# A change to a kernel

A Trainium2 kernel in raw Bass. Each change is traced through the code before it is run; then its result is given, and at the end why.

## The inputs

From the reference program:

~~~python
D_MODEL = 1024
BATCH = 1
SEQ = 256
DEPTH = 1
PLE_DIM = 256
DIFF_HEADS = 4
DIFF_HEAD_DIM = 64
DIFF_WIDTH = DIFF_HEADS * 2 * DIFF_HEAD_DIM
MOBA_HEADS = 8
MOBA_HEAD_DIM = 64
MOBA_WIDTH = MOBA_HEADS * MOBA_HEAD_DIM
MOBA_BLOCK = 256
MOBA_TOPK = 3
ROT_DIM = 16
ROPE_THETA = 500000.0
Q_CHUNK = 128
N_BRANCHES = 2
IN_COLS = 4 * DIFF_WIDTH + 4 * MOBA_WIDTH + N_BRANCHES * D_MODEL
EPS = 1e-6
SUBLN_EPS = 1e-5
D_MIX = D_MODEL
HEAD_DIM = 64
NSA_HEADS = 8
NSA_KV_HEADS = 2
NSA_WIDTH = NSA_HEADS * HEAD_DIM
KV_W = NSA_KV_HEADS * HEAD_DIM
CONV_GROUPS = 8
CONV_WIDTH = D_MIX - NSA_WIDTH
CONV_K = 3
CMP_BLK = 32
CMP_STRIDE = 16
SEL_BLK = 64
SEL_TOPN = 8
WINDOW = 512
Q_BLK = 64
FORCE_SCORE = 1e4
REL_BUCKETS = 32
REL_MAX_DIST = 128
PEER_HEADS = 8
PEER_NKEYS = 128
PEER_EXPERTS = PEER_NKEYS * PEER_NKEYS
PEER_QDIM = 128
PEER_TOPK = 16
PEER_CHUNK = 128
IN_COLS_2 = sum(IN_SIZES)
SPLIT_POINTS = tuple(int(v) for v in np.cumsum(IN_SIZES)[:-1])
def setup_inputs(seed=0):
    out = dict(first_inputs(seed))
    for name, value in second_inputs(seed + 1).items():
        if name != "x":
            out[name + "_2"] = value
    return out
def setup_inputs(seed=0):
    import zlib
    import numpy as np
    out = dict(_drawn_inputs(seed))
    spreads = {}
    factors = {'norm_g': 4.678,
     'lambda_k1': 6.171,
     'lambda_q2': 6.301,
     'lambda_k2': 2.765,
     'subln_g': 8.0,
     'ln_ffn_g_2': 4.019,
     'cmp_pe_k_2': 8.0,
     'cmp_pe_v_2': 3.416,
     'norm_attn_g_2': 4.507,
     'norm_conv_g_2': 4.831}
    for name, (base, spread) in spreads.items():
        noise = np.random.default_rng([zlib.crc32(name.encode()), seed]).standard_normal(out[name].shape)
        drawn = base * np.exp(spread * noise) if base else spread * noise
        out[name] = __import__('jax').numpy.asarray(drawn.astype(out[name].dtype))
    for name, factor in factors.items():
        out[name] = (out[name] * factor).astype(out[name].dtype)
    return out
~~~

## The kernel

This version passes the check below. Parts that the changes do not touch are left out, as marked.

~~~python
from contextlib import ExitStack
import numpy as np
import concourse.bass as bass
from concourse import mybir
F32 = mybir.dt.float32
F32R = mybir.dt.float32r
BF16 = mybir.dt.bfloat16
U32 = mybir.dt.uint32
ALU = mybir.AluOpType
ACT = mybir.ActivationFunctionType
AX = mybir.AxisListType.X
P = 128
T = 256
TT = T // P
D = 1024
KC = D // P
# ... lines 17 to 36 left out
TRI = P + T
FILL1 = [f"{n}{b}" for n, k in (("dg", 4), ("mg", 4), ("ga", 8), ("gb", 8)) for b in range(k)]
FILL2 = [f"{n}{b}" for b in range(4) for n in ("cb", "cc", "ch")]
FIRST1 = [f"{n}{b}" for n in ("dq", "dk") for b in range(4)] + ["dv"] \
    + [f"{n}{b}" for n in ("mq", "mk") for b in range(4)] + ["mv"]
FIRST2 = [f"nq{b}" for b in range(4)] + ["kc", "vc", "ks", "kw", "nv", "gt"]
# ... lines 43 to 52 stand in the diff
    for p in range(8):
        steps += [("soft", p), ("proj", fill.pop(0))] + [("subh", p - 5)] * (p >= 5) + [("proj", fill.pop(0))]
        steps += [("mod", mod.pop(0)) for _ in range(2)]
        steps.append(("turn", p))
        if p + 2 < 8:
            steps.append(("scores", p + 2))
        steps += [("proj", fill.pop(0))]
        steps.append(("pv", p))
        if p == 4:
            steps.append(("subln",))
    steps += [("subh", 3), ("ple",), ("merge",), ("out1",), ("gate",)]
    steps += [("norm", 1), ("bias", 0), ("norm", 2), ("bias", 1)]
    steps += [("proj", n) for n in FIRST2]
    steps += [("scores", 8), ("gates",), ("scores", 9), ("cmpk",), ("cmpv",)]
    fill = list(FILL2)
    steps += [("proj", fill.pop(0)), ("cmpk1",), ("cmpv1",), ("proj", fill.pop(0)), ("cmps",)]
    steps += [("soft", 8), ("proj", fill.pop(0)), ("cmpt",)]
    for p in range(8, 16):
        steps.append(("turn", p))
        if p + 2 < 16:
            steps.append(("scores", p + 2))
        if p == 15:
            steps += [("mod", 47), ("mix", 0)]
        if p + 1 < 16:
            steps += [("soft", p + 1), ("proj", fill.pop(0)), ("mod", 32 + p)]
        if p in (10, 12):
            steps.append(("proj", fill.pop(0)))
        if p in (9, 11, 13, 14):
            steps.append(("conv", (p - 8) // 2))
        if p % 2 == 1:
            steps.append(("pv", p))
    steps += [("mix", 1), ("out2",), ("norm", 3), ("wq",), ("route",)]
    assert not mod and not fill
    order = []
    for s in steps:
# ... lines 88 to 91 left out
STEPS, SLOTS = plan()
NSLOT = len(SLOTS)
SLOT_AT = {}
for _n, (_s, _i) in enumerate(SLOTS):
    SLOT_AT.setdefault(_s, _n)
SPLIT = {_n: _k for _k, _n in enumerate(n for n, (s, _) in enumerate(SLOTS) if s[0] not in ("ple", "cmpk", "cmpv"))}
# ... lines 98 to 112 left out
NPAR = _at
# ... lines 114 to 120 left out
def block_program(nc, x_t, p_t, params, consts, weights, c_rows, mods, w2k, w2v, pe, keys, u_t, v_rows, final_rows,
                  bias_dram, g_dram, out_t):
    with ExitStack() as ctx:
        def sb(name, shape, dt=F32):
            return ctx.enter_context(nc.sbuf_tensor(name, shape, dt))
        def sem(name):
            return ctx.enter_context(nc.semaphore(name))
        psum = ctx.enter_context(nc.psum_tensor("psum", [P, 8, 512], F32))
        arena = sb("arena", [P, P, T])
        ring = sb("ring", [P, RING, D])
        xres = sb("xres", [P, KC, T])
        w_hi = sb("w_hi", [P, 4, HSLOT], F32R)
        w_lo = sb("w_lo", [P, 4, HSLOT], F32R)
        h_hi = sb("h_hi", [P, KC, T], F32R)
        h_lo = sb("h_lo", [P, KC, T], F32R)
        s_sb = sb("s_sb", [P, TT * 2 * HEADS * NKEYS])
        par = sb("par", [P, NPAR])
        ident = sb("ident", [P, P])
        iota = sb("iota", [P, P])
        ones = sb("ones", [P, P])
        valid = sb("valid", [P, TT])
        mod = sb("mod", [P, 48])
# ... lines 143 to 145 left out
        small = sb("small", [P, 64])
# ... lines 147 to 160 left out
        QK, RAW, DV, MV, SIL, SIG, OT = 0, 16, 32, 36, 40, 48, 64
# ... lines 162 to 218 left out
        def y_bank(i, b):
            return psum[:, 2 + 2 * i + b, :]
# ... lines 221 to 223 left out
            return arena[:, (KCW, VCW)[which]:(KCW, VCW)[which] + 3, :]
        def abuf(n):
            return psum[:, n % 2, 0:T]
        def vbuf(n):
            return psum[:, 2 + n % 4, 0:T]
# ... lines 229 to 235 stand in the diff
        peer_in = sem("peer_in")
        slot_in = [sem(f"slot_in{i}") for i in range(RING)]
        const_set = sem("const_set")
        zero_set = sem("zero_set")
        cact_ready = sem("cact_ready")
# ... lines 241 to 243 left out
        a_done = sem("a_done")
        a_read = sem("a_read")
        v_done = sem("v_done")
# ... lines 247 to 254 left out
        half_used = sem("half_used")
# ... lines 256 to 264 left out
        h_ready = sem("h_ready")
# ... lines 266 to 358 left out
        AT = {s: n for n, s in enumerate(a_order)}
        rope_blocks = [n for n in FIRST1 if n[1] in "qk" and n[0] in "dm"]
        VT = {s: n for n, s in enumerate(v_order)}
# ... lines 362 to 384 left out
        for k in range(NSPLIT):
            s, i = SLOTS[SLOT_OF_SPLIT[k]]
            if s[0] == "merge":
                half_free[k, 0] = v_done, VT[s + (2 * i,)] + 1
                half_free[k, 1] = v_done, VT[s + (2 * i + 1,)] + 1
                continue
            last = i == SLOTS_OF.get(s[-1], 1) - 1 or s[0] != "proj"
            n_half += 1
            half_free[k, 0] = half_used, n_half
            if not last:
                n_half += 1
                half_free[k, 1] = half_used, n_half
            elif s[0] in ("wq", "gate"):
                half_free[k, 1] = a_done, filled(*s, i)
            elif s[0] in ("out1", "out2"):
                half_free[k, 1] = v_done, VT[s + (i,)] + 1
            elif s[1] in ("dv", "mv"):
                half_free[k, 1] = v_done, VT[s + (3,)] + 1
            elif s[1] in ROWS:
                half_free[k, 1] = a_done, filled(*s, TT - 1)
            else:
                half_free[k, 1] = a_done, filled(*s)
        NHALF = n_half
        first_wq = SPLIT[SLOT_AT[("wq",)]]
        first_2 = SPLIT[SLOT_AT[("proj", "nq0")]]
        WIDE = ("merge", "out1", "gate", "out2", "wq")
        def ahead(s):
            if s[0] == "soft":
                later = [x for x in STEPS[STEPS.index(s):] if x[0] == "proj"]
                return ahead(later[0]) if later else -1
            if s == ("scores", 9):
                return SPLIT[SLOT_AT[("proj", "cb0")]]
            if s == ("proj", "gt"):
                return SPLIT[SLOT_AT[s]]
# ... lines 419 to 425 stand in the diff
        def ahead_in(s, job):
            return min(SPLIT[SLOT_AT[s]] + job + 1, first_2 - 1 if s[0] == "gate" else NSPLIT - 1)
        block = ctx.enter_context(nc.Block())
        @block.sync
        def _(sp):
            def load_slot(n):
                if n >= RING:
                    if n - RING in SPLIT:
                        k = SPLIT[n - RING]
                        sp.wait_ge(lo0_done, k + 1)
                        sp.wait_ge(lo1_done, k + 1)
                    else:
# ... lines 438 to 446 stand in the diff
                sp.dma_start(dst, consts[:, CST[name][0]:CST[name][1]]).then_inc(small_in, 16)
            sp.dma_start(rel_c[0:33, :], consts[0:33, CST["rev"][0]:CST["fwd"][1]]).then_inc(small_in, 16)
            sp.dma_start(blk(PTOK, 2), p_t).then_inc(small_in, 16)
            sp.dma_start(c_act, c_rows).then_inc(small_in, 16)
            for n in range(2, RING):
                load_slot(n)
            first2 = SLOT_AT[("proj", "nq0")]
            for n in range(RING, NSLOT):
                if n == first2:
                    sp.wait_ge(x_ready, KC)
                    sp.dma_start(w2s[:, 0, :], w2k).then_inc(cmp_in, 16)
                    sp.dma_start(w2s[:, 1, :], w2v).then_inc(cmp_in, 16)
                    for w in range(2):
                        sp.dma_start(win_of(w)[:, 2, :], pe[w]).then_inc(cmp_in, 16)
                load_slot(n)
            def load_tile(src, base, s, n, waits):
                for who, value in waits:
                    sp.wait_ge(who, value)
                sp.dma_start(ring[:, (base + s) % RING, :], src[n]).then_inc(slot_in[(base + s) % RING], 16)
# ... lines 466 to 469 left out
            with sp.Fori(1, spill_from // RING) as it:
# ... lines 471 to 473 left out
            with sp.Fori(spill_from // RING, (spill_from + QUADS) // RING) as it:
                for s in range(RING):
                    n = it * RING + s
                    load_tile(u_t, NSLOT, s, n, ((lo1_done, NSPLIT + n - RING + 1),))
                    if s % 2:
                        sp.wait_ge(g_read, n - spill_from + 1)
                        at = (it * 2 + s // 2 - spill_from // 2) * (8 * GRP)
                        sp.dma_start(g_dram[:, :, bass.ds(at, 8 * GRP)],
# ... lines 482 to 490 left out
            sp.wait_ge(y_done, 16)
            sp.dma_start(final_row, final_rows).then_inc(final_row_in, 16)
            load_v(32, P)
            for k in range(4):
                sp.wait_ge(out_ready, k + 1)
                sp.dma_start(out_t[k // 2][:, half_of(k % 2)], x_rows[:, k // 2, half_of(k % 2)]).then_inc(stored, 16)
            sp.wait_ge(stored, 16 * 4)
        @block.tensor
        def _(pe_):
# ... lines 500 to 503 left out
            def take_a(n):
# ... lines 505 to 507 left out
            def take_v(n):
# ... lines 509 to 511 left out
            def mm(out, lhs, rhs, start, stop, **kw):
                return nc.tensor.matmul(out, lhs, rhs, start=start, stop=stop, **kw)
            def sum_squares(n, sq, chunks, ready):
# ... lines 515 to 518 left out
                last.then_inc(a_done, 1)
            def add_square(k, c):
                if k == 1:
                    if c == 0:
                        pe_.wait_ge(pt_done, 8)
                    out = psum[:, 6, 0:T]
                else:
                    n = AT[("norm", 3, "ssq")]
                    out = take_a(n) if c == 0 else abuf(n)
                pe_.wait_ge(squared, NORM_BASE[k] + c + 1)
                return mm(out, ones[:, :], blk(SQ + c), c == 0, c == KC - 1)
            def projection(n, slot, chunks, width, rhs, ready, take, done):
                w = slot_ready(slot)
                out = take(n)
                for c in range(chunks):
                    ready(c)
                    last = mm(out, w[:, width + c * P:width + c * P + P], rhs[:, c, :], c == 0, c == chunks - 1)
                last.then_inc(done, 1)
            def split_mms(out, half, at, rhs, first, last):
                w1, w0 = w_hi[:, half, at:at + P], w_lo[:, half, at:at + P]
                mm(out, w1, rhs[0], first, False)
                mm(out, w1, rhs[1], False, False)
                return mm(out, w0, rhs[0], False, last)
            def half_ready(k, b, low=None):
                pe_.wait_ge(hi_done, 2 * k + b + 1)
                who, value = low or ((lo0_done, lo1_done)[b], k + 1)
                pe_.wait_ge(who, value)
                return (2 * k + b) % 4
            def split_projection(n, k, ready, take=take_a, done=a_done):
                out = take(n)
                for b in range(2):
                    half = half_ready(k, b)
                    for c4 in range(4):
                        c = 4 * b + c4
# ... lines 553 to 564 stand in the diff
                if kind == "small":
                    pe_.wait_ge(small_in, 16 * 10)
                    rel = par[0:33, PAR["rel"][0]:PAR["rel"][1]]
                    for n in range(CMP_N + 8):
                        at = TRI - 16 * (n - 8) - 31 + 272
                        last = mm(psum[:, 7, n * HEADS:(n + 1) * HEADS], rel_c[0:33, at:at + P], rel, True, True)
                    last.then_inc(rel_done, 1)
                elif kind == "bias":
                    rel = par[0:33, PAR["rel"][0]:PAR["rel"][1]]
                    for hd in range(4 * s[1], 4 * s[1] + 4):
                        n = VT[("bias_row", hd)]
                        take_v(n)
                        lhs = rel[:, hd:hd + 1].to_broadcast([33, P])
                        mm(psum[:, 2 + n % 4, 0:TRI], lhs, rel_c[0:33, 0:TRI], True, True).then_inc(v_done, 1)
                elif kind == "norm":
                    k = s[1]
                    pe_.wait_ge(const_set, 1)
                    if k in (0, 2):
                        sum_squares(AT[s + ("ssq",)], blk(SQ, 8), KC,
                                    lambda c, k=k: pe_.wait_ge(squared, NORM_BASE[k] + c + 1))
                    else:
                        for c in (6, 7):
                            last = add_square(k, c)
                        last.then_inc(ssq1_done if k == 1 else a_done, 1)
                elif kind == "proj" and s[1] in ROWS:
                    while pending:
                        rope_turn(pending.pop(0))
                    jobs, width, cols = ROWS[s[1]]
                    k0, slots = SPLIT[SLOT_AT[s]], SLOTS_OF.get(s[1], 1)
                    take, at, done = (take_v, VT, v_done) if jobs == 4 else (take_a, AT, a_done)
                    pe_.wait_ge(h_ready, 8 if jobs == 4 else 16)
                    out = [take(at[s + (j,)]) for j in range(jobs)]
                    each = HSLOT // width
                    for x in range(2 * slots):
                        half = half_ready(k0 + x // 2, x % 2)
                        for j in range(jobs):
                            i, col = (j // 2, (j % 2) * T) if jobs == 4 else (j, 0)
                            for y in range(each):
# ... lines 603 to 606 left out
                                mm(o, h_hi[:, c, t], w_hi[:, half, w], c == 0, False)
                                mm(o, h_lo[:, c, t], w_hi[:, half, w], False, False)
                                last = mm(o, h_hi[:, c, t], w_lo[:, half, w], False, end)
                            if x == 2 * slots - 1:
                                last.then_inc(done, 1)
                        if x < 2 * slots - 1:
# ... lines 613 to 619 stand in the diff
                            rope_turn(pending.pop(0))
                elif kind == "gates":
                    pe_.wait_ge(a_read, filled("proj", "gt"))
                    out = take_a(AT[s])
                    for i in range(TT):
                        last = nc.tensor.transpose(out[:, P * i:P * i + P], blk(GT)[:, P * i:P * i + P], ident[:, :])
                    last.then_inc(a_done, 1)
                elif kind == "scores":
                    p = s[1]
                    while pending:
                        rope_turn(pending.pop(0))
                    if p < 8:
                        pe_.wait_ge(rope_done, 16)
                        pe_.wait_ge(v_read, VT[("proj", "mv", 3)] + 1)
                        base = QK if p < 4 else QK + 8
                        b = p % 4
                        q, k = blk(base + b), blk(base + 4 + b)
                    else:
                        pe_.wait_ge(a_read, filled("proj", "kw"))
                        pe_.wait_ge(v_read, VT[("bias_row", 7)] + 1)
# ... lines 640 to 643 left out
                    for m in range(2):
                        r = slice(DH * m, DH * m + DH)
                        mm(out[:, m, 0:P], q[r, 0:P], k[r, 0:P], True, True)
                        last = mm(out[:, m, P:TRI], q[r, P:T], k[r, :], True, True)
# ... lines 648 to 660 left out
                elif kind == "pv":
                    p = s[1]
                    pe_.wait_ge(pt_done, p + 1 if p < 8 else p + 2)
                    if p < 8:
                        pe_.wait_ge(v_read, VT[("proj", "dv" if p < 4 else "mv", 3)] + 1)
# ... lines 666 to 671 left out
                    elif p < 8:
                        v = flat(MV, 4).rearrange("p (i n) -> p i n", i=TT)
                        for m in range(2):
                            o, at = out[DH * m:DH * m + DH, :], P * (p - 4) + DH * m
                            mm(o, v[:, 0, at:at + DH], pt[:, m, 0:T], True, False)
                            last = mm(o[:, P:T], v[:, 1, at:at + DH], pt[:, m, T:TRI], False, True)
                    else:
                        pe_.wait_ge(a_read, filled("proj", "nv", TT - 1))
                        v = flat(NV, 2).rearrange("p (i n) -> p i n", i=TT)
                        for m in range(2):
                            o = out[DH * m:DH * m + DH, :]
                            mm(o, bd[:, m, (p - 8) // 2, :], cpt[:, m, :], True, False)
                            for w, pp in ((0, pt_of(p - 1)), (1, pt)):
                                at = P * w + DH * m
                                mm(o, v[:, 0, at:at + DH], pp[:, m, 0:T], False, False)
                                last = mm(o[:, P:T], v[:, 1, at:at + DH], pp[:, m, T:TRI], False, w == 1)
                    last.then_inc(a_done, 1)
                elif kind == "subln":
                    for j in range(2):
                        pe_.wait_ge(osq_done, 2 * j + 2)
                        take_a(AT[s + (j,)])
                        mm(psum[:, AT[s + (j,)] % 2, :], ones[:, :], flat(SQ + 2 * j, 2), True, True).then_inc(a_done, 1)
                elif kind == "ple":
                    for j in range(KC):
                        projection(AT[s + (j,)], SLOT_AT[s] + j // 4, 2, (j % 4) * T, blk(PTOK, 2), lambda c: None,
                                   take_a, a_done)
                elif kind == "merge":
                    pe_.wait_ge(masked_done, 8)
                    for nb in range(KC):
                        k = SPLIT[SLOT_AT[s]] + nb
                        for ab in range(2):
                            n = VT[s + (2 * nb + ab,)]
                            out = take_v(n)
                            half = half_ready(k, ab)
                            for c4 in range(4):
                                c = 4 * ab + c4
                                part_ready(kind)(c)
                                last = split_mms(out, half, c4 * P, (h_hi[:, c, :], h_lo[:, c, :]), c4 == 0, c4 == 3)
# ... lines 710 to 716 stand in the diff
                    for nb in range(KC):
                        split_projection(AT[s + (nb,)], SPLIT[SLOT_AT[s]] + nb, part_ready(kind))
                        if nb >= 2:
                            add_square(1, nb - 2)
                elif kind in ("cmpk", "cmpv"):
                    which = 0 if kind == "cmpk" else 1
                    w1 = slot_ready(SLOT_AT[s])
# ... lines 724 to 726 left out
                    out = take_a(AT[s + (0,)])
                    for l2 in range(16):
                        last = mm(out[0:DH, 0:3 * CMP_N], w1[:, l2 * DH:l2 * DH + DH],
                                  win[:, :, 2 * l2:2 * l2 + 16 * (CMP_N - 1) + 1:16], l2 == 0, l2 == 15)
                    last.then_inc(a_done, 1)
                elif kind in ("cmpk1", "cmpv1"):
# ... lines 733 to 735 left out
                    out = take_a(AT[s + (1,)])
                    if which == 0:
                        for g in range(2):
                            last = mm(out[DH * g:DH * g + DH, 0:CMP_PAD], w2s[:, 0, :], h1[:, 0, g, :], True, True)
                    else:
                        for r in range(4):
                            for g in range(2):
                                last = mm(out[32 * r:32 * r + 32, DH * g:DH * g + DH], h1[:, 1, g, :], w2s[:, 1, :],
                                          True, True)
                    last.then_inc(a_done, 1)
                elif kind == "cmps":
                    pe_.wait_ge(a_read, filled("cmpk", 1))
                    pe_.wait_ge(pt_done, 8)
                    for g in range(2):
                        for i in range(TT):
                            for r in range(4):
                                at = (i * 4 + r) * CMP_PAD
                                last = mm(psum[:, 6 + g, at:at + CMP_PAD], blk(NQ + r)[DH * g:DH * g + DH, P * i:P * i + P],
# ... lines 754 to 757 left out
                    for g in range(2):
                        for i in range(TT):
                            last = nc.tensor.transpose(turned[:, g, P * i:P * i + P], csc[:, i, g, :], ident[:, :])
                    last.then_inc(cmp_step, 1)
                elif kind == "mix":
# ... lines 763 to 771 stand in the diff
                    for x in range(4):
                        i, first = x // 2, 4 * (x % 2)
                        if x >= 2:
                            pe_.wait_ge(key_read, x - 1)
                        for m in range(2):
                            for j in range(4):
                                hd = first + j
                                pe_.wait_ge(a_read, filled("wq", hd))
                                last = mm(psum[:, 2 + 2 * (x % 2) + m, j * P:j * P + P],
# ... lines 781 to 783 left out
            def u_tile(s, n, first):
# ... lines 785 to 787 left out
                out = psum[:, UBANKS[s % 4], 0:T]
                for b in range(2):
# ... lines 790 to 794 left out
                    for c4 in range(4):
                        c = 4 * b + c4
                        last = split_mms(out, (2 * k + b) % 4, c4 * P, (h_hi[:, c, :], h_lo[:, c, :]), c == 0, c == KC - 1)
                    last.then_inc(act_done if b else half_used, 1)
# ... lines 799 to 829 left out
            def v_tile(s, n, first, final):
# ... lines 831 to 833 left out
                for b in range(2):
# ... lines 835 to 845 left out
                    last.then_inc(y_done if b else half_used, 1)
            def turn_residual():
                pe_.wait_ge(act_read, P)
                for k in range(4):
                    for c in range(4):
                        nb, t = 4 * (k % 2) + c, slice(P * (k // 2), P * (k // 2) + P)
# ... lines 852 to 874 left out
        def _(act):
            def empty(n, dst, func=ACT.Copy, cols=None, **kw):
                act.wait_ge(a_done, n + 1)
                src = abuf(n) if cols is None else abuf(n)[:, 0:cols]
                nc.scalar.activation(dst, src, func, **kw).then_inc(a_read, 1)
            def square(src, dst, done):
                nc.scalar.activation(dst, src, ACT.Square).then_inc(done, 1)
# ... lines 882 to 900 left out
            def high_u(s, n, first):
                for b in range(2):
# ... lines 903 to 907 left out
                    else:
                        act.wait_ge(half_used, NHALF + n - 1)
                    at = b * HSLOT
                    high((2 * (NSPLIT + s) + b) % 4, ring[:, (NSLOT + s) % RING, at:at + HSLOT])
            def high_parts(kind, chunks):
                for c in chunks:
# ... lines 914 to 916 left out
                    nc.scalar.activation(h_hi[:, c, :], src, ACT.Copy).then_inc(part_hi, 1)
            def norm_square(k, c):
# ... lines 919 to 923 left out
                if k and c == 0:
                    act.wait_ge(*{1: (a_done, filled("subln", 1)), 2: (ssq1_done, 1), 3: (a_done, filled("mix", 1))}[k])
                square(xres[:, c, :] if k != 1 else blk(MERGED + c), blk(SQ + c), squared)
            def highs(last):
                nonlocal k_hi
                while k_hi <= last:
                    for b in range(2):
                        high_slot(k_hi, b, SLOT_OF_SPLIT[k_hi])
                    k_hi += 1
            k_hi = 0
            for s in STEPS:
                kind = s[0]
                if kind != "norm":
                    highs(ahead(s))
                if kind in ("merge", "out1", "gate"):
                    high_parts(kind, range(KC))
                if kind in WIDE:
                    for j in range(KC):
                        highs(ahead_in(s, j))
                        if kind == "merge" and j == 0:
                            nc.scalar.activation(blk(SIG + 8, 8), blk(SIG + 8, 8), ACT.Sigmoid).then_inc(gates_ready, 1)
                        if kind == "gate":
                            act.wait_ge(v_read, VT[("merge", 2 * j + 1)] + 1)
                            empty(AT[s + (j,)], blk(SIG + j), ACT.Sigmoid)
                        if kind == "wq":
                            empty(AT[s + (j,)], blk(QP + j))
                        if kind in ("gate", "out2") and j:
                            norm_square(1 if kind == "gate" else 3, j - 1)
                if kind == "small":
                    act.wait_ge(small_in, 16 * 10)
                    act.wait_ge(lam_step, 2)
                    nc.scalar.activation(small[:, 2:4], small[:, 0:2], ACT.Exp).then_inc(cact_ready, 1)
                    nc.scalar.activation(c_act, c_act, ACT.Silu).then_inc(cact_ready, 1)
# ... lines 957 to 966 stand in the diff
                        act.wait_ge(ssq1_done, 1)
                        nc.scalar.activation(std[:, :], psum[:, 6, 0:T], ACT.Sqrt, scale=1.0 / D, bias=eps_c[:, 0:1])\
                            .then_inc(std1_ready, 1)
                    else:
                        empty(AT[s + ("ssq",)], std[:, :], ACT.Sqrt, scale=1.0 / D, bias=eps_c[:, 0:1])
                    highs(ahead(s))
                    if k != 1:
                        first = {0: 0, 2: 8, 3: 16}[k]
                        for c in range(KC):
                            act.wait_ge(t_ready, first + c + 1)
                            if c == 0 and k:
                                act.wait_ge(*((a_done, filled("gate", 7)) if k == 2 else (v_done, VT["out2", 7] + 1)))
                            if k:
                                sh = (0 if k == 2 else 24) + c
                                nc.scalar.activation(h_hi[:, c, :], blk(NTMP + c), ACT.Identity,
                                                     bias=mod[:, sh:sh + 1]).then_inc(th_done, 1)
                            else:
                                nc.scalar.activation(h_hi[:, c, :], blk(NTMP + c), ACT.Copy).then_inc(th_done, 1)
                elif kind == "proj" and s[1] in ("dv", "mv"):
                    pass
                elif kind == "gates":
                    act.wait_ge(a_done, AT[s] + 1)
                    nc.scalar.activation(gsig[:, :, :], abuf(AT[s]).rearrange("p (i n) -> p i n", i=TT)[:, :, 0:24],
                                         ACT.Sigmoid).then_inc(a_read, 1)
                elif kind == "proj" and s[1] == "nv":
                    for j in range(TT):
                        empty(AT[s + (j,)], blk(NV + j))
                elif kind == "proj" and s[1] in ("kc", "vc"):
                    act.wait_ge(a_done, AT[s] + 1)
                    win = win_of(0 if s[1] == "kc" else 1)
                    for g in range(2):
                        src = abuf(AT[s])[DH * g:DH * g + DH, :]
# ... lines 999 to 1017 left out
                elif kind == "turn":
# ... lines 1019 to 1023 left out
                    if p >= 3:
                        act.wait_ge(a_done, filled("pv", p - 3) if p < 11 else filled("pv", (p - 3) | 1))
# ... lines 1026 to 1031 left out
                elif kind == "pv":
                    p = s[1]
                    empty(AT[s], blk(OT + (p if p < 8 else 4 + (p - 9) // 2)))
                    if p < 4:
                        act.wait_ge(a_read, filled("pv", p))
                        act.wait_ge(a_done, filled("norm", 0, "ssq"))
                        square(blk(OT + p), blk(SQ + p), osq_done)
                    if p > 8:
                        act.wait_ge(a_read, filled("pv", p))
                        act.wait_ge(a_done, filled("norm", 2, "ssq"))
                        square(blk(OT + 4 + (p - 9) // 2), blk(SQ + 4 + (p - 9) // 2), osq_done)
                elif kind == "subln":
                    for j in range(2):
                        n = AT[s + (j,)]
                        act.wait_ge(a_done, n + 1)
# ... lines 1047 to 1051 left out
                elif kind in ("cmpk", "cmpv"):
                    which = 0 if kind == "cmpk" else 1
                    n = AT[s + (0,)]
                    act.wait_ge(a_done, n + 1)
# ... lines 1056 to 1061 left out
                elif kind in ("cmpk1", "cmpv1"):
# ... lines 1063 to 1065 left out
                    else:
                        n = AT[s + (1,)]
                        act.wait_ge(a_done, n + 1)
# ... lines 1069 to 1076 left out
                elif kind == "mix":
                    if s[1] == 0:
                        act.wait_ge(a_done, filled("gates"))
# ... lines 1080 to 1117 left out
            def copy_quad(s, q, more):
# ... lines 1119 to 1122 left out
                nc.scalar.activation(dst, late_of(psum[:, GBANKS[s], :]), ACT.Copy).then_inc(g_read, 1)
# ... lines 1124 to 1135 left out
            def high_v(s, n, first):
                for b in range(2):
                    act.wait_ge(slot_in[(NSLOT + P + s) % RING], slot_count(NSLOT + P + s, n - s))
                    if first:
                        act.wait_ge(*((half_used, NHALF + P + n - 1), (act_done, P + n - 1))[b])
                    elif b:
                        act.wait_ge(y_done, n - 1)
                    else:
                        act.wait_ge(half_used, NHALF + P + n - 1)
                    at = b * HSLOT
                    high((2 * (NSPLIT + P + s) + b) % 4, ring[:, (NSLOT + P + s) % RING, at:at + HSLOT])
            def high_act(s, n, count, first):
                if count is not None:
                    act.wait_ge(weighted, count)
                if first:
                    act.wait_ge(early_weighted, QUADS)
                    act.wait_ge(half_used, NHALF + P)
                else:
                    act.wait_ge(y_done, n - 3)
                nc.scalar.activation(h_hi[:, s, :], arena[:, n, :], ACT.Copy).then_inc(act_hi, 1)
# ... lines 1156 to 1166 left out
            for n in range(28, 48):
                high_v(n % 4, n, False)
                high_act(n % 4, n, None, False)
                if n < 32:
# ... lines 1171 to 1173 left out
                    nc.scalar.activation(x_rows[:, k // 2, half_of(k % 2)], psum[:, XBANKS[k], :], ACT.Copy).then_inc(xt_read, 1)
                if n in (40, 41):
                    b = n - 40
                    act.wait_ge(gate_row_done, b + 1)
                    nc.scalar.activation(gate_row[:, half_of(b)], psum[:, XBANKS[b], :], ACT.Copy).then_inc(gate_row_read, 1)
            act_tiles(48, P)
            nc.scalar.activation(small[:, 60:62], eps_c[:, :], ACT.Sqrt)
            for k in range(4):
                act.wait_ge(x3_ready, k + 1)
                nc.scalar.activation(y_gated[:, k // 2, half_of(k % 2)], x_rows[:, k // 2, half_of(k % 2)], ACT.Square,
                                     accum_out=small[:, 16 + k:17 + k]).then_inc(row_squared, 1)
# ... lines 1185 to 1188 left out
        def _(pool):
            def low(k, half, src, hi_value, done):
                pool.wait_ge(hi_done, hi_value)
                nc.gpsimd.tensor_tensor(w_lo[:, half, :], src, w_hi[:, half, :].bitcast(F32), ALU.subtract)\
                    .then_inc(done, 1)
# ... lines 1194 to 1198 left out
            for s in STEPS:
# ... lines 1200 to 1223 left out
                elif kind == "bias" and s[1]:
                    pool.wait_ge(v_read, VT[("bias_row", 7)] + 1)
# ... lines 1226 to 1232 left out
                elif kind == "ple":
                    pool.wait_ge(a_done, filled("pv", 7))
                    load_mod(24)
                    load_mod(25)
                elif kind == "proj" and s[1] in rope_blocks:
                    b = rope_blocks.index(s[1])
                    pool.wait_ge(small_in, 16 * 10)
# ... lines 1240 to 1290 left out
        def _(dve):
# ... lines 1292 to 1294 left out
            def inverse(std_value, ready):
                dve.wait_ge(a_read, std_value)
                v.reciprocal(rstd[:, :], std[:, :]).then_inc(rstd_ready, 1)
                dve.wait_ge(rstd_ready, ready)
# ... lines 1299 to 1301 left out
                    .then_inc(lo0_done, 1)
            def modulation(m):
                dve.wait_ge(mod_in[m % 2], 16 * (m // 2 + 1))
                dve.wait_ge(cact_ready, 2)
                if m:
                    dve.wait_ge(mod_done, m)
                v.tensor_tensor_reduce(junk, flat(MODR[24 <= m < 40] + 4 * (m % 2), 4), c_act, 1.0, pcol("b_mod", m),
                                       ALU.mult, ALU.add, mod[:, m:m + 1]).then_inc(mod_done, 1)
            def rope(b):
                n = VT[("rope", rope_blocks[b])]
                dve.wait_ge(v_done, n + 1)
                tmp = blk(SIG + b)
                v.tensor_tensor(tmp, vbuf(n), sin_t, ALU.mult).then_inc(v_read, 1)
                dve.wait_ge(v_read, n + 1)
                dve.wait_ge(cos_done, b + 1)
                v.tensor_tensor(blk(QK + b), blk(QK + b), tmp, ALU.add).then_inc(rope_done, 1)
            v.memset(ones[:, :], 1.0).then_inc(const_set, 1)
            v.memset(eps_c[:, 0:1], EPS)
            v.memset(eps_c[:, 1:2], SUBLN_EPS).then_inc(const_set, 1)
            def lows(last):
                nonlocal k_lo
                while k_lo <= last:
                    low(2 * k_lo % 4, ring[:, SLOT_OF_SPLIT[k_lo] % RING, 0:HSLOT], 2 * k_lo + 1)
                    k_lo += 1
            def low_parts(kind, chunks):
                for c in chunks:
                    dve.wait_ge(part_hi, PART_BASE[kind] + c + 1)
                    v.tensor_tensor(h_lo[:, c, :], part_of(kind, c)[0], h_hi[:, c, :].bitcast(F32), ALU.subtract)\
                        .then_inc(part_lo, 1)
# ... lines 1331 to 1337 stand in the diff
                if kind in ("merge", "out1", "gate"):
                    low_parts(kind, range(KC))
                if kind == "small":
                    dve.wait_ge(small_in, 16 * 10)
                    for j in range(2):
                        a, b = pcol("lam", 128 * j, 64), pcol("lam", 128 * j + 64, 64)
                        v.tensor_tensor_reduce(s_sb[:, 2048 + 64 * j:2112 + 64 * j], a, b, 1.0, 0.0, ALU.mult, ALU.add,
                                               small[:, j:j + 1]).then_inc(lam_step, 1)
                    dve.wait_ge(cact_ready, 1)
                    v.tensor_tensor(small[:, 4:5], small[:, 3:4], small[:, 2:3], ALU.subtract).then_inc(lam_step, 1)
                    dve.wait_ge(lam_step, 3)
                    v.tensor_scalar(small[:, 5:6], small[:, 4:5], -LAM_INIT, None, ALU.add).then_inc(lam_step, 1)
                    v.tensor_scalar(small[:, 6:7], pcol("subln_g"), 1.0 - LAM_INIT, None, ALU.mult).then_inc(lam_step, 1)
                    cb = s_sb[:, 1536:2048].rearrange("p (i h n) -> p i h n", i=TT, h=HEADS)
                    v.memset(s_sb[:, 1536:2048], NEG).then_inc(const_set, 1)
                    dve.wait_ge(const_set, 3)
                    dve.wait_ge(rel_done, 1)
                    for i in range(TT):
                        src = psum[:, 7, 8 * (1 - i) * HEADS:(8 * (1 - i) + CMP_N) * HEADS]
                        last = v.tensor_copy(cb[:, i, :, 0:CMP_N], src.rearrange("p (n h) -> p h n", h=HEADS))
                    last.then_inc(rel_read, 1)
                elif kind == "bias":
                    dve.wait_ge(mod_done, 39)
                    for hd in range(4 * s[1], 4 * s[1] + 4):
                        n = VT[("bias_row", hd)]
                        dve.wait_ge(v_done, n + 1)
                        v.tensor_copy(bias_rows[:, hd, :], psum[:, 2 + n % 4, 0:TRI]).then_inc(v_read, 1)
                    if s[1]:
                        modulation(39)
# ... lines 1367 to 1373 stand in the diff
                        v.scalar_tensor_tensor(gm[:, k - 2, :], mod[:, at:at + 8], 1.0,
                                               pcol(("ln_mix_g", "ln_ffn_g")[k - 2], 0, 8), ALU.add, ALU.mult)\
                            .then_inc(mod_ready, 1)
                        dve.wait_ge(mod_ready, k - 1)
                    if k == 1:
                        dve.wait_ge(h_ready, 8)
                        dve.wait_ge(x_ready, 8)
                        dve.wait_ge(a_done, filled("gate", KC - 1))
                    if k == 2:
                        dve.wait_ge(x1_ready, 8)
                    if k == 3:
                        dve.wait_ge(o_ready, 12)
                    if k == 1:
                        dve.wait_ge(std1_ready, 1)
                        v.reciprocal(rstd[:, :], std[:, :]).then_inc(rstd_ready, 1)
# ... lines 1389 to 1395 stand in the diff
                                                   ALU.mult, ALU.mult).then_inc(x1_ready, 1)
                        continue
                    first = {0: 0, 2: 8, 3: 16}[k]
                    for c in range(KC + 1):
                        if c < KC:
                            t = blk(NTMP + c)
                            gain = pcol("norm_g", c) if k == 0 else gm[:, k - 2, c:c + 1]
                            v.scalar_tensor_tensor(t, xres[:, c, :], gain, rstd[:, :], ALU.mult, ALU.mult)\
                                .then_inc(t_ready, 1)
                        if c:
                            dve.wait_ge(th_done, first + c)
                            t, hi, lo = blk(NTMP + c - 1), h_hi[:, c - 1, :].bitcast(F32), h_lo[:, c - 1, :]
                            if k:
                                sh = (0 if k == 2 else 24) + c - 1
                                v.scalar_tensor_tensor(lo, t, mod[:, sh:sh + 1], hi, ALU.add, ALU.subtract)\
# ... lines 1411 to 1416 stand in the diff
                    lows(NSPLIT - 1)
                elif kind == "proj" and s[1] in ("dv", "mv"):
                    rows = flat(DV if s[1] == "dv" else MV, 4).rearrange("p (i n) -> p i n", i=TT)
                    for j in range(4):
                        n = VT[s + (j,)]
                        dve.wait_ge(v_done, n + 1)
                        v.tensor_copy(rows[:, j // 2, (j % 2) * T:(j % 2) * T + T], vbuf(n)).then_inc(v_read, 1)
                elif kind == "proj" and s[1] in rope_blocks:
                    ropes.append(rope_blocks.index(s[1]))
                    if len(ropes) > 1:
                        rope(ropes.pop(0))
# ... lines 1428 to 1448 left out
                elif kind == "soft":
# ... lines 1450 to 1456 left out
                    if p < 4:
                        e = ex_of(p)
                        v.tensor_scalar(rs[:, 2:4], rs[:, 2:4], small[:, 5:6], None, ALU.mult).then_inc(lam_scaled, 1)
# ... lines 1460 to 1490 left out
                elif kind == "merge":
                    for nb in range(KC):
# ... lines 1493 to 1496 left out
                        dve.wait_ge(v_done, na + 1)
                        v.tensor_tensor(m_, vbuf(na), sa, ALU.mult).then_inc(v_read, 1)
                        dve.wait_ge(gates_ready, 3)
                        dve.wait_ge(v_done, nb_ + 1)
# ... lines 1501 to 1503 left out
                elif kind == "out1":
                    for nb in range(KC):
                        lows(ahead_in(s, nb))
                        n = VT[s + (nb,)]
                        dve.wait_ge(v_done, n + 1)
                        v.tensor_tensor(xres[:, nb, :], vbuf(n), xres[:, nb, :], ALU.add).then_inc(v_read, 1)
                        modulation(24 + nb)
                elif kind == "gate":
                    for nb in range(KC):
                        lows(ahead_in(s, nb))
                        dve.wait_ge(a_read, filled(*s, nb))
                        v.tensor_tensor(blk(PLE + nb), blk(PLE + nb), blk(SIG + nb), ALU.mult).then_inc(ple_step, 1)
                        dve.wait_ge(ple_step, nb + 1)
                        v.tensor_tensor(blk(MERGED + nb), xres[:, nb, :], blk(PLE + nb), ALU.add).then_inc(x_ready, 1)
# ... lines 1518 to 1573 left out
                elif kind == "out2":
                    for nb in range(KC):
                        lows(ahead_in(s, nb))
                        n = VT[s + (nb,)]
                        dve.wait_ge(v_done, n + 1)
# ... lines 1579 to 1657 left out
            v.tensor_copy(sel_2, psum[:, 4, T:2 * T]).then_inc(sel_read, 1)
            v.tensor_copy(sel_w, psum[:, 5, 0:T]).then_inc(sel_read, 1)
# ... lines 1660 to 1671 left out
            def weigh_early(q):
# ... lines 1673 to 1676 left out
                v.tensor_tensor(a, early_of(psum[:, GBANKS[q % 4], :]), a, ALU.mult).then_inc(early_weighted, 1)
# ... lines 1678 to 1733 left out
            v.tensor_tensor(small[:, 20:22], small[:, 16:20:2], small[:, 17:20:2], ALU.add).then_inc(row_ssq, 1)
            dve.wait_ge(row_std, 1)
            v.reciprocal(small[:, 24:26], small[:, 22:24]).then_inc(row_rstd, 1)
# ... lines 1737 to 1756 left out
    for base in (0, DH):
# ... lines 1758 to 1817 left out
        elif k in ("cmpk", "cmpv"):
# ... lines 1819 to 1824 left out
def kernel(**inputs):
# ... lines 1826 to 1831 left out
    par = np.zeros((P, NPAR), np.float32)
# ... lines 1833 to 1870 left out
~~~

## The check

Each version is built for the chip and then run in the instruction-level simulator with its race detector on. The run must end, and the outputs must be finite and agree with the reference within bounds. A version can fail by a data race, a semaphore race, a deadlock, NaN or inf, wrong values, a read of memory that it has not written, or a refusal by the build. The simulator fills memory that was never written with NaN and refuses most reads of bytes that still belong to an earlier tile. The race detector takes semaphore waits and drains, with what follows from them, as order. Queue order serves between TensorE's matmuls and transposes, except in the row-tile case below; on another engine it does not order a compute instruction's write after an earlier compute instruction's read, whatever the distance. It also counts as data races, when nothing orders them, two engines on one PSUM bank and 32-partition quadrant, reads included; two matmuls from different row tiles of one tiling mode into one bank and quadrant; and two Pool instructions in which different Q7 cores both read or both write the same 16 partitions, the cores being counted from each operand's start partition. A wait on an engine's compute instruction covers its earlier compute instructions. Most reads of SBUF or PSUM bytes last written under another tensor's name are refused, padding included.

## Change 1, to the kernel above

~~~diff
--- before.py
+++ after.py
@@ -43,10 +43,12 @@
 SLOTS_OF = {"dv": 4, "mv": 4, "nv": 2}
 ROWS = {"dv": (4, 512, T), "mv": (4, 512, T), "nv": (2, T, T)}
 def plan():
-    steps = [("norm", 0), ("small",)]
+    steps = [("norm", 0)]
     fill, mod = list(FILL1), list(range(24))
     for n in FIRST1:
         steps += [("proj", n)]
+        if n == "dq1":
+            steps.append(("small",))
         if n[0] == "m" and n != "mv":
             steps.append(("mod", mod.pop(0)))
     steps += [("scores", 0), ("scores", 1)]
@@ -229,7 +231,8 @@
         def scb(p):
             return psum[:, 2 + 2 * (p % 2):4 + 2 * (p % 2), 0:TRI]
         turned = psum[:, 6:8, 0:TRI]
-        x_in = sem("x_in")
+        x_in = [sem(f"x_in{i}") for i in range(2)]
+        par_in = sem("par_in")
         small_in = sem("small_in")
         sheet_in = sem("sheet_in")
         cmp_in = sem("cmp_in")
@@ -419,7 +422,9 @@
             if s[0] == "small":
                 return 1
             if s[0] == "norm":
-                return first_2 if s[1] == 2 else -1
+                return {0: 1, 2: first_2 + 1, 3: first_wq + 1}.get(s[1], -1)
+            if s == ("mix", 1):
+                return SPLIT[SLOT_AT[("out2",)]] + 1
             if s[0] == "proj":
                 return SPLIT[SLOT_AT[s]] + SLOTS_OF.get(s[1], 1)
             return -1
@@ -438,9 +443,10 @@
                         who, value = freer(n - RING)
                         sp.wait_ge(who, value)
                 sp.dma_start(ring[:, n % RING, :], weights[n]).then_inc(slot_in[n % RING], 16)
-            sp.dma_start(xres[:, :, :], x_t).then_inc(x_in, 16)
-            sp.dma_start(par[:, :], params).then_inc(x_in, 16)
+            for i in range(2):
+                sp.dma_start(xres[:, 4 * i:4 * i + 4, :], x_t[:, 4 * i:4 * i + 4, :]).then_inc(x_in[i], 16)
             load_slot(0)
+            sp.dma_start(par[:, :], params).then_inc(par_in, 16)
             load_slot(1)
             for name, dst in (("ident", ident[:, :]), ("iota", iota[:, :]), ("valid", valid[:, :]),
                               ("cos", cos_t), ("sin", sin_t), ("mask", mask), ("perm", perm)):
@@ -553,12 +559,28 @@
                         ready(c)
                         last = split_mms(out, half, c4 * P, (h_hi[:, c, :], h_lo[:, c, :]), c == 0, c == KC - 1)
                     last.then_inc(done if b else half_used, 1)
+            def split_pair(n, k, ready, take=take_a, done=a_done):
+                outs = [take(n + j) for j in range(2)]
+                for b in range(2):
+                    for c4 in range(4):
+                        c = 4 * b + c4
+                        for j in range(2):
+                            if c4 == 0:
+                                half_ready(k + j, b)
+                            ready(c)
+                            last = split_mms(outs[j], (2 * (k + j) + b) % 4, c4 * P, (h_hi[:, c, :], h_lo[:, c, :]),
+                                             c == 0, c == KC - 1)
+                            if c4 == 3:
+                                last.then_inc(done if b else half_used, 1)
             def part_ready(kind):
                 return lambda c: pe_.wait_ge(part_lo, PART_BASE[kind] + c + 1)
             def rope_turn(b):
                 pe_.wait_ge(a_read, filled("proj", rope_blocks[b]))
                 out = take_v(VT[("rope", rope_blocks[b])])
                 mm(out, perm, blk(RAW + b), True, True).then_inc(v_done, 1)
+            pe_.wait_ge(const_set, 1)
+            for _ in range(11):
+                mm(psum[:, 7, 0:P], ones[:, :], ones[:, :], True, True)
             pending = []
             for s in STEPS:
                 kind = s[0]
@@ -613,7 +635,10 @@
                             last.then_inc(half_used, 1)
                 elif kind == "proj":
                     base = 0 if s[1] in FIRST1 + FILL1 else 8
-                    split_projection(AT[s], SPLIT[SLOT_AT[s]], lambda c, base=base: pe_.wait_ge(h_ready, base + c + 1))
+                    if s[1] in ("dq0", "nq0"):
+                        split_pair(AT[s], SPLIT[SLOT_AT[s]], lambda c, base=base: pe_.wait_ge(h_ready, base + c + 1))
+                    elif s[1] not in ("dq1", "nq1"):
+                        split_projection(AT[s], SPLIT[SLOT_AT[s]], lambda c, base=base: pe_.wait_ge(h_ready, base + c + 1))
                     if s[1] in rope_blocks:
                         pending.append(rope_blocks.index(s[1]))
                         if len(pending) > 1:
@@ -710,7 +735,10 @@
                             last.then_inc(v_done, 1)
                 elif kind in ("out1", "out2"):
                     for nb in range(KC):
-                        split_projection(VT[s + (nb,)], SPLIT[SLOT_AT[s]] + nb, part_ready(kind), take_v, v_done)
+                        if kind == "out2" and nb == 0:
+                            split_pair(VT[s + (nb,)], SPLIT[SLOT_AT[s]] + nb, part_ready(kind), take_v, v_done)
+                        elif kind == "out1" or nb != 1:
+                            split_projection(VT[s + (nb,)], SPLIT[SLOT_AT[s]] + nb, part_ready(kind), take_v, v_done)
                         if kind == "out2" and nb >= 2:
                             add_square(3, nb - 2)
                 elif kind == "gate":
@@ -763,9 +791,10 @@
                     counts = ((8, 9, 10, 11), (5, 6, 7, 12))[s[1]]
                     sum_squares(AT[s], blk(SQ + 4 * s[1], 4), 4, lambda c, n=counts: pe_.wait_ge(osq_done, n[c]))
                 elif kind == "wq":
-                    for nb in range(KC):
-                        split_projection(AT[s + (nb,)], SPLIT[SLOT_AT[s]] + nb,
-                                         lambda c: pe_.wait_ge(h_ready, 16 + c + 1))
+                    h_chunk = lambda c: pe_.wait_ge(h_ready, 16 + c + 1)
+                    split_pair(AT[s + (0,)], SPLIT[SLOT_AT[s]], h_chunk)
+                    for nb in range(2, KC):
+                        split_projection(AT[s + (nb,)], SPLIT[SLOT_AT[s]] + nb, h_chunk)
                 elif kind == "route":
                     pe_.wait_ge(peer_in, 16)
                     pe_.wait_ge(v_read, NVB)
@@ -957,10 +986,13 @@
                 elif kind == "norm":
                     k = s[1]
                     if k == 0:
-                        act.wait_ge(x_in, 32)
                         act.wait_ge(const_set, 2)
                     for c in range(KC) if k in (0, 2) else (KC - 1,):
+                        if k == 0 and c % 4 == 0:
+                            act.wait_ge(x_in[c // 4], 16)
                         norm_square(k, c)
+                    if k == 0:
+                        highs(0)
                     if k:
                         act.wait_ge(rstd_ready, {1: 1, 2: 2, 3: 5}[k])
                     if k == 1:
@@ -1331,7 +1363,7 @@
             k_lo, ropes = 0, []
             for s in STEPS:
                 kind = s[0]
-                while ropes and not (kind == "mod" or kind == "proj" and s[1] in rope_blocks):
+                while ropes and not (kind in ("mod", "small") or kind == "proj" and s[1] in rope_blocks):
                     rope(ropes.pop(0))
                 if kind != "norm":
                     lows(ahead(s))
@@ -1367,7 +1399,10 @@
                 elif kind == "norm":
                     k = s[1]
                     if k == 0:
-                        dve.wait_ge(x_in, 32)
+                        for i in range(2):
+                            dve.wait_ge(x_in[i], 16)
+                        dve.wait_ge(par_in, 16)
+                        lows(0)
                     if k >= 2:
                         dve.wait_ge(mod_done, (24, 48)[k - 2])
                         at = (8, 32)[k - 2]
@@ -1389,7 +1424,6 @@
                         dve.wait_ge(rstd_ready, 2)
                     else:
                         inverse(filled(*s, "ssq"), {0: 1, 2: 3, 3: 6}[k])
-                        lows(ahead(s))
                     if k == 1:
                         for c in range(KC):
                             v.scalar_tensor_tensor(xres[:, c, :], blk(MERGED + c), pcol("final_g", c), rstd[:, :],
@@ -1411,6 +1445,8 @@
                                     .then_inc(h_ready, 1)
                             else:
                                 v.tensor_tensor(lo, t, hi, ALU.subtract).then_inc(h_ready, 1)
+                        if c in (1, 2):
+                            lows(ahead(s) - 2 + c)
                 elif kind == "mod":
                     modulation(s[1])
                 elif kind == "wq":
~~~

### Trace

1. The hunks in order.
 - `plan`: `("small",)` moves from before `FIRST1` to just after `("proj","dq1")`.
 - Semaphores: `x_in` becomes two, and `par_in` is new.
 - `ahead`: norm 0, 2, 3 and `("mix",1)` now name a split slot.
 - SP: `xres` is loaded in two halves, and `par` after slot 0.
 - PE: new `split_pair`, and 11 warm-up matmuls into PSUM bank 7.
 - PE: `dq0/dq1`, `nq0/nq1`, the first two `out2` and the first two `wq` become pairs.
 - ACT norm 0: waits `x_in` per half, and `highs(0)` is early.
 - DVE: the rope flush skips `small`; norm 0 waits both halves and `par_in`; `lows` moves into the chunk loop.

2. The input semaphores. Each `x_in[i]` gets one DMA and 16. ACT waits `x_in[c // 4]` at c = 0 and 4, before squaring `xres[:, c, :]`. DVE waits both, then `par_in` 16, before `pcol("norm_g", c)`. The halves cover chunks 0–3 and 4–7, all of `xres`. Later readers of `par` on PE and DVE stand behind `small_in` in `small`. On DVE the norm 0 wait on `par_in` covers them. On PE, `rel` in `small` follows `h_ready` waits of dq0, which DVE raised after `par_in`, so that closes too.

3. Warm-up. `pe_.wait_ge(const_set, 1)` precedes the matmuls. DVE's first increment is on `v.memset(ones[:, :], 1.0)`, so `ones` is written. Bank 7 takes 128 fp32 columns, 512 bytes of 2 KiB. The next user of bank 7 is `small` on PE itself; DVE reads after `rel_done`. Each `small` matmul starts with `True`, so no sum carries over.

4. `split_pair` counts, dq0 with k = 0. Halves are (2·0+0)%4 = 0 and (2·1+0)%4 = 2 for b = 0, then 1 and 3 for b = 1. Increments come as `half_used` 1 (k=0), `half_used` 2 (k=1), then `a_done` for dq0, then dq1. `half_free` expects `half_used` 1 for k=0, 2 for k=1, and half 1 by `a_done filled(...)`. The order agrees. For `out2` the same holds with `v_done`, and `add_square(3, nb - 2)` starts at nb = 2, so skipping nb = 1 loses nothing.

5. Could a pair wait for ever? dq needs highs and lows of k = 0 and 1.
 - ACT gives `highs(0)` before the std, then `highs(ahead(s))` = `highs(1)`.
 - DVE gives `lows(0)` early, and at c = 2 `lows(1 - 2 + 2)` = `lows(1)`. DVE's loop waits only on ACT's `th_done` and, in `lows(1)`, on ACT's `hi_done`, and ACT after `highs(1)` waits only on `t_ready`, so no cycle forms there.
 - At norm 2, `highs(first_2 + 1)` needs the halves of slot first_2 − 1, the last `gate` slot, which PE finished before norm 1. At norm 3 it needs the last `out2` slot, already computed.
 - At `("mix",1)` it needs the last projection of the fill, already issued.
 - Pool's own loop of lows is left out.

6. PSUM of the pairs. `take_a` lines are left out, but the two `abuf` banks are n%2, so a pair needs both predecessors read. Before `wq` the nearer one is the norm 3 square sum, which ACT empties before `highs(ahead(s))`. Before nq0 it is the norm 2 sum, emptied likewise. `out2` uses two of four `vbuf` banks. These close.

7. The moved `small`: which waits went with it? On PE, `small` holds `pe_.wait_ge(small_in, 16 * 10)`, and DVE and ACT have the same wait in theirs. Those waits used to stand before every projection. Now PE runs norm 0, dq0, dq1, and only then `small`. Does anything in dq0 or dq1 use the sheets loaded under `small_in`?

8. PE by hand. At dq0, `pending` = [0], with no turn. At dq1, `split_projection` is skipped, `pending` = [0, 1], `len(pending) > 1` is true, and `rope_turn(0)` runs inside step dq1. It executes `pe_.wait_ge(a_read, filled("proj", rope_blocks[b]))`, `take_v`, then `mm(out, perm, blk(RAW + b), True, True)`. `perm` is written by SP in the loop ending `.then_inc(small_in, 16)`. PE has not yet waited on `small_in`.

9. Does another wait carry that order?
 - `a_read` for dq0 comes from ACT, whose printed `small_in` wait is now also after dq1. ACT's branch for a rope block is left out.
 - The pair's `h_ready` chain goes through `x_in`, `par_in`, `const_set` and slot loads, none of them `small_in`.
 - Pool waits `small_in` in its rope block, but its product goes to `cos_done`, which PE does not wait on here.
 - `slot_in` does not help here: dq0 and dq1 need only slots 0 and 1, which SP queues before `perm`.

10. The same on DVE. At dq1, `ropes` = [0, 1], so `rope(0)` runs: wait `v_done`, then `v.tensor_tensor(tmp, vbuf(n), sin_t, ALU.mult)`. `sin_t` also arrives under `small_in`. The `cos_done` wait, which would carry Pool's `small_in` wait, stands after this read. The change that lets `ropes` survive step `small` does not alter the pop at dq1. Thus this read too precedes DVE's own `small_in` wait.

11. Forecast. The pairing, the early highs and lows, and the input split hold on the printed lines. The fault met first is PE's read of `perm` in `rope_turn(0)` with no ordering after SP's load of it. In time the small loads may well have landed, so values could come out right, yet the detector needs a wait chain and the printed code has none. A hidden wait in ACT's dq0 branch is the one thing that could alter this. A data race is expected.

Verdict before the run: it fails with a data race (chance of passing: 12 in 100).

### Result

The version failed with a data race.

~~~text
RaceCondition: Single-core race (core 0)
READ(arena) without proper synchronization with prior op WRITE(arena) that updates small_in to 112, but this READ only waited on small_in >= 0. The prior op is SDMA packets on HWDGE queue of SP (qSPDynamicHW) engines 0,1,2,3,4,5,6,7,8,9,10,11,12,13,14,15 (#11 on engine 0).
Prior Instruction I-63 :  SP DMACopy out=[dt.float32@arena_set+31616:[[32768, 128], [1, 128]]] in=[dt.float32@consts_set+128:[[2178, 128], [1, 128]]] queue=qSPDynamicHW mode=Copy oob_is_err=True cce_op=AluOpType.bypass single_packet=False ant_dge_precooked=True  update:S[small_in]+=16
Current Instruction I-757 :  PE Matmult wait:S[a_read]>=2 out=[dt.float32@psum_set+1024:[[4096, 128], [1, 256]]] in=[dt.float32@arena_set+4096:[[32768, 128], [1, 256]], dt.float32@arena_set+31616:[[32768, 128], [1, 128]]] start_tensor_calc=True stop_tensor_calc=True tile_size=(128, 128) tile_position=(0, 0)  update:S[v_done]++1
~~~

## Trying a fix

Step 8's fault: I-757 is `rope_turn(0)`, I-63 the `perm` load, whose update reaches 112, the seventh increment of 16; the PE read waited on 0. The wait belongs in `rope_turn`. Step 10's `sin_t` read gets one in DVE's `rope`, keeping `small` moved.

~~~diff
--- before.py
+++ after.py
@@ -576,4 +576,5 @@
                 return lambda c: pe_.wait_ge(part_lo, PART_BASE[kind] + c + 1)
             def rope_turn(b):
+                pe_.wait_ge(small_in, 16 * 10)
                 pe_.wait_ge(a_read, filled("proj", rope_blocks[b]))
                 out = take_v(VT[("rope", rope_blocks[b])])
@@ -1341,4 +1342,5 @@
                                        ALU.mult, ALU.add, mod[:, m:m + 1]).then_inc(mod_done, 1)
             def rope(b):
+                dve.wait_ge(small_in, 16 * 10)
                 n = VT[("rope", rope_blocks[b])]
                 dve.wait_ge(v_done, n + 1)
~~~

Both first readers now wait for all ten small loads, 160, before touching `perm` or `sin_t`. SP issues these loads without waiting on compute, after slots 0 and 1, so the waits should close no cycle, and no count changes. The remaining risk is a second fault in the pairs, the earlier highs and lows or the split inputs, where some Pool, ACT and take lines are left out. The printed orders there agree, so a pass is likely. Chance of passing: 80 in 100.

The patched version passed the check.

The run confirms that the patched program ends with no race on `perm` and correct values in the simulator; it was not run on a chip. The patch cures the fault and keeps the whole change. `rope_turn(0)` now waits for all ten loads, though it needs one; step `small`, which comes next on PE, waits for the same count anyway. A semaphore of its own for `perm` would also serve, not run. The wait in `rope` is not proven needed, since PE's wait should reach DVE through `v_done`.

## Why change 1 failed

In the earlier kernel `small` preceded `FIRST1`, so its wait for all ten loads stood ahead of every turn on PE and every `rope` on DVE. The rule that decides the case comes from the message and the Trainium skill's DMA page: that a DMA was issued earlier does not show that its data landed; its full semaphore count does. A chip could read a stale `perm` whenever the load lands late; this was not tried on a chip.

The trace in hindsight. The forecast was right. Steps 8 and 9 decided it, by popping `pending` at dq1 and then searching for another chain. Step 9 left ACT's dq0 branch open because its lines are left out, and step 11 kept that as the one reservation; the message settles it, since the `a_read` wait carried no order after the load. Step 10's second read, of `sin_t` in `rope(0)`, is not named by the message; the patched version waits there. Step 5 left Pool's loop of lows open, and step 6 the `take_a` lines; the patched version, which keeps the pairing, shows that neither stops the run in the simulator.

To carry over. When a step that holds a DMA wait is moved later in a schedule, list each load that its semaphore covers and check the steps now ahead of it for readers, including work deferred from one step into the next, as `rope_turn(0)` is at dq1.
